# A change to a kernel

A Trainium2 kernel in Tile for eight cores. Each change is traced through the code before it is run; then its result is given, and at the end why.

## The inputs

From the reference program:

~~~python
D_MODEL = 1024
BATCH = 1
SEQ = 1024
DEPTH = 1
PLE_DIM = 256
HG_WIDTH = 512
HG_HEADS = 4
HG_DK = HG_WIDTH // HG_HEADS
HG_CHUNK = 64
AT_WIDTH = D_MODEL - HG_WIDTH
AT_HEAD_DIM = 64
AT_Q_HEADS = AT_WIDTH // AT_HEAD_DIM
AT_KV_HEADS = 2
AT_GROUP = AT_Q_HEADS // AT_KV_HEADS
WINDOW = 128
D_FF = 2816
CONV_W = 3
EPS = 1e-6
MASK_VALUE = -1e30
LB_FLOOR = 1e-30
SPLIT_SIZES = [HG_WIDTH, HG_WIDTH, HG_WIDTH, HG_WIDTH, AT_WIDTH,
               AT_KV_HEADS * AT_HEAD_DIM, AT_KV_HEADS * AT_HEAD_DIM]
IN_WIDTH = sum(SPLIT_SIZES)
kernel_name = "hymba_style_hgrn2_swa_sink_convffn_ple"
_drawn_inputs = setup_float32
def setup_float32(seed: int = 0) -> dict:
    key = jax.random.key(0)
    ks = jax.random.split(key, 20)
    f32 = jnp.float32
    nrm = lambda k, shape, s: jax.random.normal(k, shape, f32) * s
    res_scale = (2.0 * DEPTH) ** -0.5
    return {
        "x": nrm(ks[0], (BATCH, SEQ, D_MODEL), 1.0),
        "p": nrm(ks[1], (DEPTH, BATCH, SEQ, PLE_DIM), 1.0),
        "g_mix": 1.0 + nrm(ks[2], (DEPTH, D_MODEL), 0.02),
        "w_in": nrm(ks[3], (DEPTH, D_MODEL, IN_WIDTH), D_MODEL ** -0.5),
        "lb_logits": nrm(ks[4], (DEPTH, HG_WIDTH), 0.1),
        "hg_norm_g": 1.0 + nrm(ks[5], (DEPTH, HG_WIDTH), 0.02),
        "attn_sinks": nrm(ks[6], (DEPTH, AT_Q_HEADS), 0.5),
        "w_out": nrm(ks[7], (DEPTH, D_MODEL, D_MODEL), D_MODEL ** -0.5 * res_scale),
        "g_ffn": 1.0 + nrm(ks[8], (DEPTH, D_MODEL), 0.02),
        "w_up": nrm(ks[9], (DEPTH, D_MODEL, 2 * D_FF), D_MODEL ** -0.5),
        "conv_w": nrm(ks[10], (DEPTH, CONV_W, D_FF), CONV_W ** -0.5),
        "conv_b": nrm(ks[11], (DEPTH, D_FF), 0.01),
        "w_down": nrm(ks[12], (DEPTH, D_FF, D_MODEL), D_FF ** -0.5 * res_scale),
        "g_ple": 1.0 + nrm(ks[13], (DEPTH, D_MODEL), 0.02),
        "w_ple_gate": nrm(ks[14], (DEPTH, D_MODEL, D_MODEL), D_MODEL ** -0.5),
        "w_ple_up": nrm(ks[15], (DEPTH, PLE_DIM, D_MODEL), PLE_DIM ** -0.5 * res_scale),
        "g_final": 1.0 + nrm(ks[16], (D_MODEL,), 0.02),
    }
def setup_float32(seed=0):
    import zlib
    import numpy as np
    out = dict(_drawn_inputs(seed))
    spreads = {}
    factors = {'g_mix': 8.0,
     'hg_norm_g': 28.605,
     'attn_sinks': 200.0,
     'g_ffn': 5.658,
     'conv_b': 33.57,
     'g_ple': 200.0,
     'g_final': 23.358,
     'w_ple_gate': 9.067}
    for name, (base, spread) in spreads.items():
        noise = np.random.default_rng([zlib.crc32(name.encode()), seed]).standard_normal(out[name].shape)
        drawn = base * np.exp(spread * noise) if base else spread * noise
        out[name] = __import__('jax').numpy.asarray(drawn.astype(out[name].dtype))
    for name, factor in factors.items():
        out[name] = (out[name] * factor).astype(out[name].dtype)
    return out
def setup_inputs():
    return {k: jnp.asarray(v).astype(jnp.bfloat16) for k, v in setup_float32(0).items()}
~~~

## The kernel

This version passes the check below.

~~~python
from concourse import mybir
import concourse.bass as bass
from concourse.masks import make_identity
BF = mybir.dt.bfloat16
F32 = mybir.dt.float32
I32 = mybir.dt.int32
ALU = mybir.AluOpType
ACTF = mybir.ActivationFunctionType
AX = mybir.AxisListType
EPS = 1e-6
SIZES = (128, 128, 96)
WARM1 = 2
NEG = -1e30
GROUPS = [list(range(8))]
MESH = ("core_a", "core_b", "hbm")
def input_shard_spec():
    return {
        "p": (None, None, MESH, None),
        "w_down": (None, MESH, None),
        "conv_w": (None, None, MESH),
        "conv_b": (None, MESH),
    }
def kernel(tc, ins, outs):
    nc = tc.nc
    with (
        tc.sbuf_pool(name="wp", bufs=1) as wp,
        tc.sbuf_pool(name="cp", bufs=1) as cp,
        tc.sbuf_pool(name="sp", bufs=2) as sp,
        tc.psum_pool(name="ps", bufs=1) as psp,
        tc.manual_schedule(),
    ):
        body(tc, nc, ins, outs, wp, cp, sp, psp)
def body(tc, nc, ins, outs, wp, cp, sp, psp):
    V, A, P, T, SY = nc.vector, nc.scalar, nc.gpsimd, nc.tensor, nc.sync
    def bank(name, shape=(128, 512), dt=F32):
        return psp.tile(list(shape), dt, name=name, tag="b", bufs=5)
    def accbank(name, shape=(128, 512), dt=F32):
        return psp.tile(list(shape), dt, name=name, tag="acc", bufs=2)
    def big(i, name, shape=(128, 8, 512)):
        return cp.tile(list(shape), BF, name=name, tag=f"big{i}")
    def tile(name, shape, dt=F32, **kw):
        return cp.tile(list(shape), dt, name=name, **kw)
    x = ins["x"]
    w_in = ins["w_in"][0].rearrange("(k p) c -> p k c", p=128)
    wf, wq, wi, wg, waq = (big(i, n) for i, n in ((2, "wf"), (3, "wq"), (4, "wi"), (5, "wg"), (1, "waq")))
    wkv = wp.tile([128, 8, 256], BF, name="wkv", tag="w4")
    grow = tile("grow", (24, 128), BF)
    A.dma_start(out=wf[:, 0:4, :], in_=w_in[:, 0:4, 512:1024])
    for i, n in enumerate(("g_mix", "g_ffn", "g_ple")):
        A.dma_start(out=grow[i * 8:(i + 1) * 8, :], in_=ins[n][0].rearrange("(k p) -> k p", p=128))
    spid = SY.partition_id()
    xo = tile("xo", (128, 1024), BF, tag="t2e")
    xp = tile("xp", (128, 1024), BF, tag="t2d")
    SY.dma_start(out=xo[:], in_=x[0, bass.ds(spid * 128, 128), :])
    SY.dma_start(out=wf[:, 4:8, :], in_=w_in[:, 4:8, 512:1024])
    SY.dma_start(out=xp[:], in_=x[0, bass.ds(((spid + 7) % 8) * 128, 128), :])
    tab = tile("tab", (128, 8, 8))
    cm = tile("cm", (128, 8))
    wz = tile("wz", (128, 512), BF)
    V.memset(wz[:], 0.0)
    dumm = tile("dumm", (128, 1))
    V.memset(dumm[:], 0.0)
    ones_f = tile("ones_f", (128, 128))
    V.memset(ones_f[:], 1.0)
    ones_b = tile("ones_b", (128, 1), BF)
    V.memset(ones_b[:], 1.0)
    A.activation(out=dumm[:], in_=dumm[:], func=ACTF.Sigmoid)
    ident = tile("ident", (128, 128), BF)
    make_identity(nc, ident[:])
    identf = tile("identf", (128, 128))
    V.tensor_copy(out=identf[:], in_=ident[:])
    si = tile("si", (128, 32), I32)
    ti = tile("ti", (128, 32), I32)
    P.iota(si[:], pattern=[[0, 32]], base=0, channel_multiplier=1)
    P.iota(ti[:], pattern=[[1, 32]], base=0, channel_multiplier=0)
    mhalf = tile("mhalf", (128, 4))
    P.memset(mhalf[:], -0.5)
    P.memset(tab[:], 1.0)
    P.affine_select(out=tab[:], in_=tab[:], pattern=[[1, 8], [-1, 8]], compare_op=ALU.is_ge,
                    fill=0.0, base=-1, channel_multiplier=0)
    SY.dma_start(out=cm[:], in_=tab[:, bass.ds(spid, 1), :].rearrange("p a b -> p (a b)"))
    SY.dma_start(out=wq[:], in_=w_in[:, :, 0:512])
    SY.dma_start(out=wkv[:], in_=w_in[:, :, 2560:2816])
    SY.dma_start(out=wi[:], in_=w_in[:, :, 1024:1536])
    sinkb = tile("sinkb", (128, 8), BF)
    SY.dma_start(out=sinkb[:], in_=ins["attn_sinks"][0:1, :].to_broadcast([128, 8]))
    SY.dma_start(out=waq[:], in_=w_in[:, :, 2048:2560])
    SY.dma_start(out=wg[:], in_=w_in[:, :, 1536:2048])
    hgn = tile("hgn", (128, 512), BF)
    SY.dma_start(out=hgn[:], in_=ins["hg_norm_g"][0:1, :].to_broadcast([128, 512]))
    w_out = wp.tile([128, 8, 1024], BF, name="w_out")
    wov = ins["w_out"][0].rearrange("(k p) c -> p k c", p=128)
    SY.dma_start(out=w_out[:, 4:6, :], in_=wov[:, 4:6, :])
    band = tile("band", (128, 256))
    P.memset(band[:], 0.0)
    P.affine_select(out=band[:, 0:128], in_=band[:, 0:128], pattern=[[1, 128]], compare_op=ALU.is_ge,
                    fill=NEG, base=-1, channel_multiplier=-1)
    P.affine_select(out=band[:, 128:256], in_=band[:, 128:256], pattern=[[-1, 128]], compare_op=ALU.is_ge,
                    fill=NEG, base=0, channel_multiplier=1)
    attT = tile("attT", (128, 4, 128), BF)
    P.memset(attT[:], 0.0)
    sc = tile("sc", (128, 8, 64), F32, tag="t2c")
    P.memset(sc[:, 0, :], 0.0)
    xf = tile("xf", (128, 32))
    ge = tile("ge", (128, 32))
    xi = tile("xi", (128, 32), I32)
    V.tensor_single_scalar(si[:], si[:], 31, op=ALU.bitwise_and)
    V.tensor_tensor(out=xi[:], in0=si[:], in1=ti[:], op=ALU.bitwise_xor)
    V.tensor_tensor(out=ge[:], in0=ti[:], in1=si[:], op=ALU.is_ge)
    V.tensor_scalar(out=xf[:], in0=xi[:], scalar1=1.0, scalar2=None, op0=ALU.add)
    V.tensor_tensor(out=xf[:], in0=xf[:], in1=ge[:], op=ALU.mult)
    geq = tile("geq", (128, 7, 32), BF)
    for i, m in enumerate((0, 1, 2, 4, 8, 16, 32)):
        V.tensor_scalar(out=geq[:, i], in0=xf[:], scalar1=float(m + 1), scalar2=None, op0=ALU.is_ge)
    msk = tile("msk", (128, 6, 32), BF)
    V.tensor_tensor(out=msk[:], in0=geq[:, 0:6], in1=geq[:, 1:7], op=ALU.subtract)
    def warm(n, rhs):
        wb = psp.tile([128, 512], F32, name="wb", tag="wb", bufs=1)
        for _ in range(n):
            T.matmul(wb[:], lhsT=wz[:, 0:128], rhs=rhs, start=True, stop=True)
    junk = tile("junk", (128, 1024), BF)
    junk2 = tile("junk2", (128, 512), BF)
    warm(8, wz[:])
    def sumsq(src, name):
        ss = tile(name + "_ss", (128, 2))
        A.activation(out=junk[:, 0:512], in_=src[:, 0:512], func=ACTF.Square, scale=1.0 / 32.0, accum_out=ss[:, 0:1])
        V.scalar_tensor_tensor(out=junk2[:], in0=src[:, 512:1024], scalar=1.0 / 1024.0, in1=src[:, 512:1024],
                               op0=ALU.mult, op1=ALU.mult, accum_out=ss[:, 1:2])
        return ss
    def rstd(ss, name):
        r = tile(name + "_r", (128, 1))
        V.tensor_scalar(out=r[:], in0=ss[:, 0:1], scalar1=ss[:, 1:2], scalar2=EPS, op0=ALU.add, op1=ALU.add)
        P.tensor_tensor(out=r[:], in0=r[:], in1=mhalf[:, 0:1], op=ALU.pow)
        return r
    def transposed(src, name):
        tp = bank(name + "_tp", (128, 8, 128), BF)
        for k in range(8):
            T.transpose(tp[:, k, :], src[:, k * 128:(k + 1) * 128], ident[:])
        return tp
    def row_scale_pe(r, name):
        dg = sp.tile([128, 128], F32, name=name + "_dg", tag="dg")
        V.tensor_scalar(out=dg[:], in0=identf[:], scalar1=r[:, 0:1], scalar2=None, op0=ALU.mult)
        rb = accbank(name + "_rb", (128, 128))
        T.matmul(rb[:], lhsT=ones_f[:], rhs=dg[:], start=True, stop=True)
        return rb
    def row_scale_sb(rb, name):
        rbs = sp.tile([128, 128], F32, name=name + "_rbs", tag="rbs")
        V.tensor_copy(out=rbs[:], in_=rb[:])
        return rbs
    uu = tile("uu", (128, 8, 256), BF, tag="t4c")
    ug = tile("ug", (128, 2, 8, 128), F32, tag="t8c")
    def gained(tp, s):
        for k in range(8):
            A.activation(out=ug[:, s, k, :], in_=tp[:, k, :], func=ACTF.Copy, scale=gT[:, k:k + 1])
    def scaled(rbs, s, o):
        V.tensor_tensor(out=uu[:, o:o + 4, 128 * s:128 * s + 128], in0=ug[:, s, o:o + 4, :],
                        in1=rbs[:].unsqueeze(1).to_broadcast([128, 4, 128]), op=ALU.mult)
    gT = tile("gT", (128, 24))
    gps = accbank("gps", (128, 24), BF)
    T.transpose(gps[:], grow[:], ident[0:24, 0:24])
    V.tensor_copy(out=gT[:], in_=gps[:])
    sso_ = sumsq(xo, "xo")
    ro_ = rstd(sso_, "xo")
    xo_tp = transposed(xo, "xo")
    gained(xo_tp, 1)
    warm(3, wz[:])
    rbo = row_scale_pe(ro_, "xo")
    ssp_ = sumsq(xp, "xp")
    rbso = row_scale_sb(rbo, "xo")
    warm(2, wz[:])
    xp_tp = transposed(xp, "xp")
    scaled(rbso, 1, 0)
    scaled(rbso, 1, 4)
    rp_ = rstd(ssp_, "xp")
    gained(xp_tp, 0)
    def projT(ps, w, hs):
        for h in hs:
            for k in range(8):
                T.matmul(ps[:, h, :], lhsT=w[:, k, h * 128:(h + 1) * 128], rhs=uu[:, k, 128:256],
                         start=(k == 0), stop=(k == 7))
    def projN(ps, w):
        for k in range(8):
            T.matmul(ps[:], lhsT=uu[:, k, 128:256], rhs=w[:, k, :], start=(k == 0), stop=(k == 7))
    LEV = (1, 2, 4, 8, 16, 32, 64)
    QAall = tile("QAall", (128, 8, 512), BF, tag="t8a")
    KCall = tile("KCall", (128, 8, 512), BF, tag="t8b")
    QA = [QAall[:, i] for i in range(8)]
    KC = [KCall[:, i] for i in range(8)]
    psf = bank("psf", (128, 4, 128))
    projT(psf, wf, range(4))
    rbp = row_scale_pe(rp_, "xp")
    psq = bank("psq", (128, 4, 128))
    projT(psq, wq, range(4))
    f = tile("f", (128, 512), F32, tag="t2a")
    psf2 = psf[:].rearrange("p h t -> p (h t)")
    A.activation(out=f[:], in_=psf2, func=ACTF.Sigmoid)
    A.activation(out=KC[0], in_=psf2, func=ACTF.Sigmoid, scale=-1.0)
    wkd = tile("wkd", (128, 8, 2, 128), BF, tag="wkd")
    for o in (0, 64):
        P.tensor_copy(out=wkd[:, :, :, o:o + 64], in_=wkv[:, :, 0:128].rearrange("p k (g d) -> p k g d", g=2))
    fb = tile("fb", (128, 1))
    bandb = tile("bandb", (128, 2, 256), BF)
    V.tensor_scalar(out=fb[:], in0=cm[:, 0:1], scalar1=-1.0, scalar2=-NEG, op0=ALU.add, op1=ALU.mult)
    for i in range(2):
        V.tensor_scalar(out=bandb[:, i, 0:128], in0=band[:, 0:128], scalar1=fb[:, 0:1], scalar2=None, op0=ALU.add)
        V.tensor_copy(out=bandb[:, i, 128:256], in_=band[:, 128:256])
    V.tensor_scalar(out=f[:], in0=f[:], scalar1=1e-30, scalar2=None, op0=ALU.add)
    TT = {1: f}
    def decay(m):
        nb = 512 // (2 * m)
        tv = TT[m][:, 0:2 * nb].rearrange("p (n two) -> p n two", two=2)
        TT[2 * m] = tile(f"TN{m}", (128, nb))
        V.tensor_tensor(out=TT[2 * m][:], in0=tv[:, :, 0], in1=tv[:, :, 1], op=ALU.mult)
    rbsp = row_scale_sb(rbp, "xp")
    for m in (1, 2):
        decay(m)
    scaled(rbsp, 0, 0)
    scaled(rbsp, 0, 4)
    psq2 = psq[:].rearrange("p h t -> p (h t)")
    sq = sp.tile([128, 512], F32, name="sq", tag="sg_")
    A.activation(out=sq[:], in_=psq2, func=ACTF.Sigmoid)
    q0b = tile("q0b", (128, 512), BF)
    V.tensor_tensor(out=q0b[:], in0=psq2, in1=sq[:], op=ALU.mult)
    V.tensor_tensor(out=QA[0], in0=q0b[:], in1=f[:], op=ALU.mult)
    psl = [bank("pslA", (128, 4, 4, 32)), None]
    def small_level(i, qt, kt):
        pa = psl[i // 4]
        for h in range(4):
            for b in range(4):
                c0 = h * 128 + b * 32
                T.matmul(pa[32 * b:32 * b + 32, i % 4, h, :], lhsT=kt[:, c0:c0 + 32], rhs=qt[:, c0:c0 + 32],
                         start=True, stop=True, tile_position=(0, 32 * b))
    def level(i, tasks=()):
        m = LEV[i]
        nb = 512 // (2 * m)
        view = lambda t: t.rearrange("p (n two m) -> p n two m", two=2, m=m)
        qo, qn, ko, kn = view(QA[i]), view(QA[i + 1]), view(KC[i]), view(KC[i + 1])
        tv = TT[m][:, 0:2 * nb].rearrange("p (n two) -> p n two", two=2)
        t0 = tv[:, :, 0].unsqueeze(2).to_broadcast([128, nb, m])
        t1 = tv[:, :, 1].unsqueeze(2).to_broadcast([128, nb, m])
        n0 = nb // 4
        V.tensor_tensor(out=qn[:, :, 1, :], in0=qo[:, :, 1, :], in1=t0, op=ALU.mult)
        V.tensor_tensor(out=kn[:, 0:n0, 0, :], in0=ko[:, 0:n0, 0, :], in1=t1[:, 0:n0], op=ALU.mult)
        P.tensor_tensor(out=kn[:, n0:nb, 0, :], in0=ko[:, n0:nb, 0, :], in1=t1[:, n0:nb], op=ALU.mult)
        A.activation(out=kn[:, :, 1, :], in_=ko[:, :, 1, :], func=ACTF.Copy)
        A.activation(out=qn[:, :, 0, :], in_=qo[:, :, 0, :], func=ACTF.Copy)
    level(0)
    decay(4)
    psk = bank("psk", (128, 2, 256))
    for g in range(2):
        for k in range(8):
            T.matmul(psk[:, g, :], lhsT=wkd[:, k, g, :], rhs=uu[:, k, :], start=(k == 0), stop=(k == 7))
    small_level(0, q0b[:], KC[0])
    small_level(1, QA[0], KC[0])
    psi = bank("psi")
    projN(psi, wi)
    for i in range(1, 7):
        level(i)
        if i < 5:
            decay(LEV[i + 2])
    small_level(2, QA[1], KC[1])
    small_level(3, QA[2], KC[2])
    psa = bank("psa", (128, 4, 128))
    projT(psa, waq, range(4))
    vN = tile("vN", (128, 512), BF)
    A.activation(out=vN[:], in_=psi[:], func=ACTF.Copy)
    kT = tile("kT", (128, 2, 256), BF)
    A.activation(out=kT[:], in_=psk[:], func=ACTF.Copy)
    aqT = tile("aqT", (128, 4, 128), BF)
    A.activation(out=aqT[:], in_=psa[:], func=ACTF.Copy, scale=0.125)
    sA = tile("sA", (128, 6, 4, 32), BF)
    A.copy(out=sA[:, 0:4], in_=psl[0][:])
    psl[1] = bank("pslB", (128, 4, 4, 32))
    pa = psl[1]
    small_level(4, QA[3], KC[3])
    small_level(5, QA[4], KC[4])
    for h in range(4):
        for b in (0, 64):
            c0 = h * 128 + b
            T.matmul(pa[b:b + 32, 2, h, :], lhsT=KC[5][:, c0:c0 + 32], rhs=QA[5][:, c0 + 32:c0 + 64],
                     start=True, stop=True, tile_position=(0, b))
    send = tile("send", (128, 8, 33))
    sendb = send[:].bitcast(BF)
    V.tensor_copy(out=send[:, :, 32].rearrange("p (h two) -> p h two", two=2),
                  in_=TT[128][:].unsqueeze(2).to_broadcast([128, 4, 2]))
    tk = bank("tk", (128, 4, 128), BF)
    for h in range(4):
        T.transpose(tk[:, h, :], KC[7][:, h * 128:(h + 1) * 128], ident[:])
    kN = tile("kN", (128, 4, 128), BF)
    V.tensor_copy(out=kN[:], in_=tk[:])
    pa64 = accbank("pa64", (64, 4, 64))
    for h in range(4):
        c0 = h * 128
        T.matmul(pa64[:, h, :], lhsT=KC[6][:, c0:c0 + 64], rhs=QA[6][:, c0 + 64:c0 + 128], start=True, stop=True)
    warm(1, wz[:])
    pst = bank("pst", (128, 4, 128))
    for h in range(4):
        T.matmul(pst[:, h, :], lhsT=kN[:, h, :], rhs=vN[:, h * 128:(h + 1) * 128], start=True, stop=True)
    A.copy(out=sA[:, 4:6], in_=psl[1][:, 0:2])
    V.tensor_copy(out=sendb[:, :, 0:64], in_=pst[:].rearrange("p h (two v) -> p (h two) v", two=2))
    rec1 = tile("rec1", (128, 8, 33))
    rec1b = rec1[:].bitcast(BF)
    send2 = tile("send2", (128, 8, 64), BF)
    rec2 = tile("rec2", (128, 8, 64), BF)
    crow = tile("crow", (4, 352), BF)
    pin = tile("pin", (128, 256), BF)
    wua = wp.tile([128, 8, 352], BF, name="wua")
    wub = wp.tile([128, 8, 352], BF, name="wub")
    w_up = ins["w_up"][0].rearrange("(k p) c -> p k c", p=128)
    mx = tile("mx", (128, 8))
    nmx = tile("nmx", (128, 8))
    sume = tile("sume", (128, 8))
    es = tile("es", (128, 8))
    rs = tile("rs", (128, 8))
    nsink = tile("nsink", (128, 8))
    V.tensor_scalar(out=nsink[:].rearrange("p (g h i) -> p g h i", g=2, h=2),
                    in0=sinkb[:].rearrange("p (g i h) -> p g h i", g=2, i=2), scalar1=-1.0, scalar2=None, op0=ALU.mult)
    yT = tile("yT", (128, 8, 128), BF)
    pr_sb = tile("pr_sb", (128, 8, 256), BF, tag="t4a")
    pT = tile("pT", (128, 8, 2, 128), BF, tag="t4b")
    av = tile("av", (128, 2, 128), BF)
    scs = {}
    def scores(g, hh):
        s_ = bank(f"sc{g}{hh}", (128, 2, 256))
        T.matmul(s_[:], lhsT=ident[:], rhs=bandb[:], start=True, stop=False)
        for i in range(2):
            T.matmul(s_[:, i, :], lhsT=aqT[64 * hh:64 * hh + 64, 2 * g + i, :],
                     rhs=kT[64 * hh:64 * hh + 64, g, :], start=False, stop=(i == 1))
        scs[g, hh] = s_
    def softmax(g, hh):
        b2 = slice(4 * g + 2 * hh, 4 * g + 2 * hh + 2)
        V.tensor_reduce(out=mx[:, b2], in_=scs[g, hh][:], axis=AX.X, op=ALU.max)
        V.scalar_tensor_tensor(out=nmx[:, b2], in0=mx[:, b2], scalar=-1.0, in1=nsink[:, b2],
                               op0=ALU.mult, op1=ALU.min)
        for i in range(2):
            h, sl = 4 * g + 2 * i + hh, 4 * g + 2 * hh + i
            A.activation(out=pr_sb[:, h, :], in_=scs[g, hh][:, i, :], func=ACTF.Exp,
                         bias=nmx[:, sl:sl + 1], accum_out=sume[:, sl:sl + 1])
    def sinks(g):
        g4 = slice(4 * g, 4 * g + 4)
        V.tensor_tensor(out=es[:, g4], in0=nmx[:, g4], in1=nsink[:, g4], op=ALU.subtract)
        A.activation(out=es[:, g4], in_=es[:, g4], func=ACTF.Exp)
    def normalized(g):
        g4 = slice(4 * g, 4 * g + 4)
        V.tensor_tensor(out=sume[:, g4], in0=sume[:, g4], in1=es[:, g4], op=ALU.add)
        V.reciprocal(out=rs[:, g4].rearrange("p (i h) -> p i h", i=2),
                     in_=sume[:, g4].rearrange("p (h i) -> p i h", h=2))
        for h in range(4 * g, 4 * g + 4):
            V.tensor_scalar(out=pr_sb[:, h, :], in0=pr_sb[:, h, :], scalar1=rs[:, h:h + 1], scalar2=None, op0=ALU.mult)
    def probsT(g):
        tps = bank("tps", (128, 4, 2, 128), BF)
        for hh in range(4):
            for s in range(2):
                T.transpose(tps[:, hh, s, :], pr_sb[:, g * 4 + hh, s * 128:(s + 1) * 128], ident[:])
        V.tensor_copy(out=pT[:, 4 * g:4 * g + 2], in_=tps[:, 0:2])
        A.copy(out=pT[:, 4 * g + 2:4 * g + 4], in_=tps[:, 2:4])
    def values(g):
        for hh in range(4):
            h = 4 * g + hh
            o = 64 * (h % 2)
            for s in range(2):
                T.matmul(pvb[o:o + 64, h // 2, :], lhsT=av[:, s, 64 * g:64 * g + 64], rhs=pT[:, h, s, :],
                         start=(s == 0), stop=(s == 1), tile_position=(0, o))
    with tc.collective(replica_groups=GROUPS, shared_outs=[rec1[:], rec2[:]], sems=2) as cc:
        n = cc.remote_dma_broadcast_einops(rec1[:], send[:], remote_sem=cc.sems[0], rearrange="R p S f -> S p R f")
        P.memset(w_out[:, 6, 0:2], 0.0)
        SY.dma_start(out=w_out[:, 6:8, :], in_=wov[:, 6:8, :])
        P.memset(w_out[:, 0, 0:2], 0.0)
        SY.dma_start(out=w_out[:, 0:2, :], in_=wov[:, 0:2, :])
        P.tensor_tensor(out=sA[:], in0=sA[:], in1=msk[:].unsqueeze(2).to_broadcast([128, 6, 4, 32]), op=ALU.mult)
        P.tensor_tensor(out=sA[:, 0:3], in0=sA[:, 0:3], in1=sA[:, 3:6], op=ALU.add)
        P.tensor_tensor(out=sA[:, 0], in0=sA[:, 0], in1=sA[:, 1], op=ALU.add)
        for g in range(2):
            for hh in range(2):
                scores(g, hh)
        psg = bank("psg")
        projN(psg, wg)
        psv = accbank("psv", (128, 2, 128))
        for s in range(2):
            for k in range(8):
                T.matmul(psv[:, s, :], lhsT=uu[:, k, 128 * s:128 * s + 128], rhs=wkv[:, k, 128:256],
                         start=(k == 0), stop=(k == 7))
        softmax(0, 0)
        softmax(0, 1)
        sinks(0)
        th = sp.tile([128, 512], F32, name="th", tag="sg_")
        for b in (0, 64):
            A.copy(out=attT[b:b + 32, :, b + 32:b + 64], in_=pa[b:b + 32, 2])
        A.copy(out=attT[0:64, :, 64:128], in_=pa64[:])
        A.activation(out=th[:], in_=psg[:], func=ACTF.Tanh, scale=0.5)
        cc.wait_inc(cc.sems[0], n, acquire=[rec1[:]])
        V.tensor_copy(out=sc[:, 1, :], in_=rec1b[:, 0, 0:64])
        for j in range(1, 7):
            V.scalar_tensor_tensor(out=sc[:, j + 1, :], in0=sc[:, j, :], scalar=rec1[:, j, 32:33],
                                   in1=rec1b[:, j, 0:64], op0=ALU.mult, op1=ALU.add)
        V.tensor_copy(out=send2[:], in_=sc[:])
        n = cc.remote_dma_broadcast_einops(rec2[:], send2[:], remote_sem=cc.sems[1], rearrange="R p S f -> S p R f")
        P.memset(w_out[:, 2, 0:2], 0.0)
        for b in range(4):
            b32 = slice(32 * b, 32 * b + 32)
            P.tensor_tensor(out=attT[b32, :, b32], in0=sA[b32, 0], in1=sA[b32, 2], op=ALU.add)
        gg = tile("gg", (128, 512), F32, tag="t2b")
        P.tensor_tensor(out=gg[:], in0=th[:], in1=hgn[:], op=ALU.mult)
        P.tensor_tensor(out=gg[:], in0=gg[:], in1=hgn[:], op=ALU.add)
        SY.dma_start(out=w_out[:, 2:4, :], in_=wov[:, 2:4, :])
        SY.dma_start(out=crow[0:3, :], in_=ins["conv_w"][0])
        SY.dma_start(out=crow[3:4, :], in_=ins["conv_b"][0:1, :])
        SY.dma_start(out=pin[:], in_=ins["p"][0, 0])
        SY.dma_start(out=wua[:], in_=w_up[:, :, bass.ds(spid * 352, 352)])
        cc.wait_inc(cc.sems[1], n, acquire=[rec2[:]])
    softmax(1, 0)
    softmax(1, 1)
    sinks(1)
    PC = (2, 2, 4)
    hTb = [bank(f"hT{i}", (128, nk, 128)) for i, nk in enumerate(PC)]
    hT = [b_[:, i, :] for b_, nk in zip(hTb, PC) for i in range(nk)]
    for b_, nk in zip(hTb, PC):
        T.matmul(b_[:], lhsT=wz[:, 0:128], rhs=wz[:, 0:128 * nk], start=True, stop=False)
    for d in range(8):
        T.matmul(hT[d], lhsT=xo[:, d * 128:(d + 1) * 128], rhs=ident[:], start=False, stop=False)
    normalized(0)
    V.tensor_copy(out=av[:], in_=psv[:])
    po = accbank("po", (128, 4, 128))
    for h in range(4):
        T.matmul(po[:, h, :], lhsT=attT[:, h, :], rhs=vN[:, h * 128:(h + 1) * 128], start=True, stop=False)
        T.matmul(po[:, h, :], lhsT=QA[7][:, h * 128:(h + 1) * 128], rhs=rec2[:, 2 * h:2 * h + 2, :],
                 start=False, stop=True)
    t1_ = tile("t1_", (128, 512), BF)
    y = tile("y", (128, 512), BF)
    sso = tile("sso", (128, 4))
    ro = tile("ro", (128, 4))
    for h in range(4):
        A.activation(out=junk[:, 0:128], in_=po[:, h, :], func=ACTF.Square, scale=128 ** -0.5, accum_out=sso[:, h:h + 1])
    pvb = accbank("pvb", (128, 4, 128))
    probsT(0)
    V.tensor_scalar(out=ro[:], in0=sso[:], scalar1=EPS, scalar2=None, op0=ALU.add)
    P.tensor_tensor(out=ro[:], in0=ro[:], in1=mhalf[:, 0:4], op=ALU.pow)
    normalized(1)
    V.scalar_tensor_tensor(out=t1_[:], in0=po[:].rearrange("p h v -> p (h v)"), scalar=0.5, in1=gg[:],
                           op0=ALU.mult, op1=ALU.mult)
    values(0)
    probsT(1)
    for h in range(4):
        V.tensor_scalar(out=y[:, h * 128:(h + 1) * 128], in0=t1_[:, h * 128:(h + 1) * 128], scalar1=ro[:, h:h + 1],
                        scalar2=None, op0=ALU.mult)
    values(1)
    A.copy(out=yT[:, 4:8, :], in_=pvb[:])
    ty = bank("ty", (128, 4, 128), BF)
    for k in range(4):
        T.transpose(ty[:, k, :], y[:, k * 128:(k + 1) * 128], ident[:])
    V.tensor_copy(out=yT[:, 0:4, :], in_=ty[:])
    A.activation(out=dumm[:], in_=dumm[:], func=ACTF.Silu)
    KP = [(0, 0), (0, 1), (1, 0), (1, 1), (2, 0), (2, 1), (2, 2), (2, 3)]
    u2 = [tile(f"u2_{o}", (128, nk, 128), BF) for o, nk in enumerate(PC)]
    uab = big(0, "uab", (128, 2, 8, 256))
    ua = [uab[:, 0], uab[:, 1], big(1, "ua2")[:]]
    h1t = tile("h1t", (128, 2, 1024), F32, tag="t8c")
    h1Ts, h1 = h1t[:, 0].rearrange("p (k t) -> p k t", k=8), h1t[:, 1]
    sqb = tile("sqb", (128, 8, 128), BF, tag="t2c")
    rball = tile("rball", (128, 8, 128), F32, tag="t4c")
    wd = [wp.tile([s, 1024], BF, name=f"wd{j}") for j, s in enumerate(SIZES)]
    wpu = wp.tile([128, 2, 1024], BF, name="wpu", tag="w4")
    wpg_v = ins["w_ple_gate"][0].rearrange("(k p) c -> p k c", p=128)
    wpg = [big(4 + o, f"wpg{o}", (128, 4, 1024)) for o in range(2)]
    gfin = tile("gfin", (128, 1024), BF, tag="t2d")
    def up_mm(ps, w, j, rh, ks):
        s = SIZES[j]
        for k in ks:
            o, i = KP[k]
            T.matmul(ps[:], lhsT=w[:, k, j * 128:j * 128 + s],
                     rhs=ua[o].rearrange("p r (i t) -> p r i t", t=128)[:, 4 * rh:4 * rh + 4, i, :],
                     start=(k == 0), stop=(k == 7))
    with tc.collective(replica_groups=GROUPS, shared_outs=[uab[:], ua[2], rball[:]], sems=4) as cc:
        ns = []
        def ag(o, dst, src):
            ns.append(cc.remote_dma_broadcast_einops(dst, src, remote_sem=cc.sems[o], repeat="R p f -> S p R f"))
        d0 = 0
        for o, nk in enumerate(PC):
            for d in range(d0, d0 + nk):
                for k in (4, 5, 6, 7, 0, 1, 2, 3):
                    T.matmul(hT[d], lhsT=w_out[:, k, d * 128:(d + 1) * 128], rhs=yT[:, k, :],
                             start=False, stop=(k == 3 and d == d0 + nk - 1))
            src = hTb[o][:]
            V.tensor_tensor(out=u2[o][:], in0=src,
                            in1=gT[:, 8 + d0:8 + d0 + nk].unsqueeze(2).to_broadcast([128, nk, 128]), op=ALU.mult)
            A.activation(out=sqb[:, d0:d0 + nk, :], in_=src, func=ACTF.Square, scale=1.0 / 32.0)
            ag(o, ua[o], u2[o][:].rearrange("p k t -> p (k t)"))
            d0 += nk
        P.memset(wub[:, 0, 0:2], 0.0)
        SY.dma_start(out=wub[:], in_=w_up[:, :, bass.ds(spid * 352 + 2816, 352)])
        for i, (lo, nk) in enumerate(((0, 2), (2, 2), (4, 4))):
            A.copy(out=h1Ts[:, lo:lo + nk, :], in_=hTb[i][:])
        for o, dst in enumerate(ua):
            cc.wait_inc(cc.sems[o], ns[o], acquire=[dst])
        warm(WARM1, wz[:])
        pss = [bank("psu", (SIZES[j], 512)) for j in range(3)]
        for j in range(2):
            up_mm(pss[j], wua, j, 0, (0, 1))
        msb = accbank("msb", (128, 1))
        for k in range(8):
            T.matmul(msb[:], lhsT=sqb[:, k, :], rhs=ones_b[:], start=(k == 0), stop=(k == 7))
        r1 = tile("r1", (128, 1))
        V.tensor_scalar(out=r1[:], in0=msb[:], scalar1=EPS, scalar2=None, op0=ALU.add)
        P.tensor_tensor(out=r1[:], in0=r1[:], in1=mhalf[:, 0:1], op=ALU.pow)
        up_mm(pss[2], wua, 2, 0, (0, 1))
        rb1 = row_scale_sb(row_scale_pe(r1, "r1"), "r1")
        ag(3, rball[:], rb1[:])
        P.memset(wd[0][:, 0:2], 0.0)
        for j, s in enumerate(SIZES):
            SY.dma_start(out=wd[j][:], in_=ins["w_down"][0, j * 128:j * 128 + s, :])
        SY.dma_start(out=wpu[:], in_=ins["w_ple_up"][0].rearrange("(k p) c -> p k c", p=128))
        for o in range(2):
            SY.dma_start(out=wpg[o][:], in_=wpg_v[:, 4 * o:4 * o + 4, :])
        SY.dma_start(out=gfin[:], in_=ins["g_final"][:].unsqueeze(0).to_broadcast([128, 1024]))
        cc.wait_inc(cc.sems[3], ns[3], acquire=[rball[:]])
    pu = tile("pu", (128, 1024), BF, tag="t2b")
    apad = [tile(f"apad{j}", (s, 1026), BF) for j, s in enumerate(SIZES)]
    for j, s in enumerate(SIZES):
        P.memset(apad[j][:, 0:2], 0.0)
    hid = [[tile(f"hid{j}_{rh}", (s, 512), BF) for rh in range(2)] for j, s in enumerate(SIZES)]
    rbf = rball[:].rearrange("p r t -> p (r t)")
    gls = {}
    gla = tile("gla", (128, 3, 512), F32, tag="t8b")
    cvs = {}
    def conv_a(ps, j, rh):
        s, c = SIZES[j], 512 * rh
        V.tensor_tensor(out=apad[j][:, 2 + c:2 + c + 512], in0=ps[:], in1=rbf[0:s, c:c + 512], op=ALU.mult)
        cv = sp.tile([128, 512], F32, name="cv", tag="cc_")
        A.activation(out=cv[0:s], in_=apad[j][:, 2 + c:514 + c], func=ACTF.Identity, scale=cT[0:s, j, 2:3],
                     bias=cT[0:s, j, 3:4])
        cvs[j] = cv
    def conv_b(j, rh):
        s, c = SIZES[j], 512 * rh
        cv = cvs[j]
        V.scalar_tensor_tensor(out=cv[0:s], in0=apad[j][:, 1 + c:513 + c], scalar=cT[0:s, j, 1:2],
                               in1=cv[0:s], op0=ALU.mult, op1=ALU.add)
        V.scalar_tensor_tensor(out=cv[0:s], in0=apad[j][:, c:512 + c], scalar=cT[0:s, j, 0:1],
                               in1=cv[0:s], op0=ALU.mult, op1=ALU.add)
        sg_ = sp.tile([128, 512], F32, name="sg_", tag="sg_")
        A.activation(out=sg_[0:s], in_=cv[0:s], func=ACTF.Silu)
        gl = gla[0:s, j, :]
        P.tensor_tensor(out=gl, in0=sg_[0:s], in1=rbf[0:s, c:c + 512], op=ALU.mult)
        gls[j] = gl
    def gated(ps, j, rh):
        V.tensor_tensor(out=hid[j][rh][:], in0=gls[j], in1=ps[:], op=ALU.mult)
    for j in range(3):
        up_mm(pss[j], wua, j, 0, (2, 3))
    cT = tile("cT", (128, 3, 4))
    for j, s in enumerate(SIZES):
        cps = accbank("cps", (128, 4), BF)
        T.transpose(cps[0:s, :], crow[:, j * 128:j * 128 + s], ident[0:4, 0:4])
        V.tensor_copy(out=cT[0:s, j, :], in_=cps[0:s, :])
    pTt = tile("pTt", (128, 2, 128), BF)
    tpp = accbank("tpp", (128, 2, 128), BF)
    for k in range(2):
        T.transpose(tpp[:, k, :], pin[:, k * 128:(k + 1) * 128], ident[:])
    V.tensor_copy(out=pTt[:], in_=tpp[:])
    hN = accbank("hN")
    for d in range(4):
        T.transpose(hN[:, d * 128:(d + 1) * 128], h1Ts[:, d, :], identf[:])
    A.copy(out=h1[:, 0:512], in_=hN[:])
    for j in range(3):
        up_mm(pss[j], wua, j, 0, (4, 5, 6, 7))
    hN = accbank("hN")
    for d in range(4):
        T.transpose(hN[:, d * 128:(d + 1) * 128], h1Ts[:, 4 + d, :], identf[:])
    A.copy(out=h1[:, 512:1024], in_=hN[:])
    conv_a(pss[0], 0, 0)
    conv_a(pss[1], 1, 0)
    conv_b(0, 0)
    conv_a(pss[2], 2, 0)
    conv_b(1, 0)
    conv_b(2, 0)
    for j in range(3):
        ps = bank("psu", (SIZES[j], 512))
        up_mm(ps, wub, j, 0, range(8))
        gated(ps, j, 0)
    for j in range(3):
        ps = bank("psu", (SIZES[j], 512))
        up_mm(ps, wua, j, 1, range(8))
        conv_a(ps, j, 1)
        conv_b(j, 1)
    for nh in range(2):
        ps = accbank("pspu")
        for k in range(2):
            T.matmul(ps[:], lhsT=pTt[:, k, :], rhs=wpu[:, k, nh * 512:(nh + 1) * 512], start=(k == 0), stop=(k == 1))
        A.copy(out=pu[:, nh * 512:(nh + 1) * 512], in_=ps[:])
    for j in range(3):
        ps = bank("psu", (SIZES[j], 512))
        up_mm(ps, wub, j, 1, range(8))
        gated(ps, j, 1)
    KT = (3, 2, 2, 1)
    K0 = (0, 3, 5, 7)
    hh = tile("hh", (128, 2, 1024), F32, tag="t8a")
    h2, hg3 = hh[:, 0], hh[:, 1]
    ssq = tile("ssq", (128, 4))
    pt_, rt_ = [], []
    for lst, o, nm in ((pt_, 2, "part"), (rt_, 0, "rec")):
        b0, b1 = (big(o + i, f"{nm}{i}", (128, 4096)) for i in range(2))
        for t, lo, nk in ((b0, 0, 3), (b1, 0, 2), (b1, 2048, 2), (b0, 3072, 1)):
            lst.append(t[:, lo:lo + 1024 * nk].rearrange("p (s f) -> p s f", s=8))
    part, rec = pt_, rt_
    u3 = tile("u3", (128, 8, 128), BF, tag="t2a")
    h1g = tile("h1g", (128, 128))
    V.tensor_scalar(out=h1g[:], in0=h1Ts[:, 7, :], scalar1=gT[:, 23:24], scalar2=None, op0=ALU.mult)
    gate = [accbank(f"gate{nh}") for nh in range(2)]
    A.activation(out=dumm[:], in_=dumm[:], func=ACTF.Sigmoid)
    def rsum(q):
        c = slice(K0[q] * 128, (K0[q] + KT[q]) * 128)
        ps = bank("psr", (128, 128 * KT[q]))
        for r in range(8):
            T.matmul(ps[:], lhsT=ident[:], rhs=rec[q][:, r, :], start=(r == 0), stop=(r == 7))
        V.tensor_tensor(out=h2[:, c], in0=ps[:], in1=h1[:, c], op=ALU.add)
        A.activation(out=junk[:, c], in_=h2[:, c], func=ACTF.Square, scale=1.0 / 32.0, accum_out=ssq[:, q:q + 1])
    def rtrans(q):
        n = KT[q]
        tp = bank("u3t", (128, n, 128))
        for i in range(n):
            k = K0[q] + i
            T.transpose(tp[:, i, :], h2[:, k * 128:(k + 1) * 128], identf[:])
        V.tensor_tensor(out=u3[:, K0[q]:K0[q] + n, :], in0=tp[:],
                        in1=gT[:, 16 + K0[q]:16 + K0[q] + n].unsqueeze(2).to_broadcast([128, n, 128]), op=ALU.mult)
    def rgate(q):
        for k in range(K0[q], K0[q] + KT[q]):
            for nh in range(2):
                T.matmul(gate[nh][:], lhsT=u3[:, k, :], rhs=wpg[k // 4][:, k % 4, nh * 512:(nh + 1) * 512],
                         start=(k == 0), stop=(k == 7))
    with tc.collective(replica_groups=GROUPS, shared_outs=[*rec], sems=4) as cc:
        ns = []
        for q in range(4):
            w = 128 * KT[q]
            per = 512 // w
            for i0 in range(0, 8, per):
                ps = bank("psd", (128, per, w))
                for i in range(per):
                    rb = i0 + i
                    for j in range(3):
                        T.matmul(ps[:, i, :], lhsT=hid[j][rb // 4][:, (rb % 4) * 128:(rb % 4 + 1) * 128],
                                 rhs=wd[j][:, K0[q] * 128:K0[q] * 128 + w], start=(j == 0), stop=(j == 2))
                (A.copy if (i0 // per) % 2 else V.tensor_copy)(out=part[q][:, i0:i0 + per, :], in_=ps[:])
            ns.append(cc.remote_dma_broadcast_einops(rec[q], part[q], remote_sem=cc.sems[q],
                                                     rearrange="R p S f -> S p R f"))
        for q in range(4):
            cc.wait_inc(cc.sems[q], ns[q], acquire=[rec[q]])
        rsum(0)
        rsum(1)
        rtrans(0)
        rsum(2)
        rgate(0)
        rtrans(1)
        l3 = bank("l3", (128, 128))
        for r in range(8):
            T.matmul(l3[:], lhsT=rec[3][:, r, :], rhs=ident[:], start=(r == 0), stop=(r == 7))
        V.scalar_tensor_tensor(out=u3[:, 7, :], in0=l3[:], scalar=gT[:, 23:24], in1=h1g[:], op0=ALU.mult, op1=ALU.add)
        rsum(3)
        rgate(1)
        rtrans(2)
        rgate(2)
        rgate(3)
    def rstd_sum(parts, n, name):
        r = tile(name, (128, 1))
        V.tensor_scalar(out=r[:], in0=parts[:, 0:1], scalar1=parts[:, 1:2], scalar2=EPS, op0=ALU.add, op1=ALU.add)
        for i in range(2, n):
            V.tensor_tensor(out=r[:], in0=r[:], in1=parts[:, i:i + 1], op=ALU.add)
        P.tensor_tensor(out=r[:], in0=r[:], in1=mhalf[:, 0:1], op=ALU.pow)
        return r
    r2 = rstd_sum(ssq, 4, "r2")
    h3 = tile("h3", (128, 1024), F32, tag="t4a")
    gt = tile("gt", (128, 1024), BF, tag="t4b")
    ss3 = tile("ss3", (128, 2))
    hv = [slice(nh * 512, (nh + 1) * 512) for nh in range(2)]
    for c, nh in zip(hv, range(2)):
        A.activation(out=gt[:, c], in_=gate[nh][:], func=ACTF.Sigmoid, scale=r2[:, 0:1])
    for c, nh in zip(hv, range(2)):
        V.tensor_tensor(out=gt[:, c], in0=gt[:, c], in1=pu[:, c], op=ALU.mult)
        V.tensor_tensor(out=h3[:, c], in0=h2[:, c], in1=gt[:, c], op=ALU.add)
        A.activation(out=junk[:, c], in_=h3[:, c], func=ACTF.Square, scale=1.0 / 32.0, accum_out=ss3[:, nh:nh + 1])
        if nh == 0:
            P.tensor_tensor(out=hg3[:, c], in0=h3[:, c], in1=gfin[:, c], op=ALU.mult)
    r3 = rstd_sum(ss3, 2, "r3")
    fint = tile("fint", (128, 2, 512), BF, tag="t2e")
    fin = [fint[:, o] for o in range(2)]
    fa = [big(2 + o, f"fa{o}") for o in range(2)]
    V.tensor_tensor(out=hg3[:, hv[1]], in0=h3[:, hv[1]], in1=gfin[:, hv[1]], op=ALU.mult)
    A.activation(out=fin[0], in_=hg3[:, hv[0]], func=ACTF.Copy, scale=r3[:, 0:1])
    V.tensor_scalar(out=fin[1], in0=hg3[:, hv[1]], scalar1=r3[:, 0:1], scalar2=None, op0=ALU.mult)
    out_v = outs[0][0].rearrange("(r p) d -> p r d", p=128)
    with tc.collective(replica_groups=GROUPS, shared_outs=[fa[0][:], fa[1][:]], sems=2) as cc:
        ns = []
        for o in range(2):
            ns.append(cc.remote_dma_broadcast_einops(fa[o][:], fin[o], remote_sem=cc.sems[o], repeat="R p f -> S p R f"))
        for o in range(2):
            cc.wait_inc(cc.sems[o], ns[o], acquire=[fa[o][:]])
            SY.dma_start(out=out_v[:, :, o * 512:(o + 1) * 512], in_=fa[o][:])
~~~

## The check

Each version is built for the chip and then run in the instruction-level simulator with its race detector on. The run must end, and the outputs must be finite and agree with the reference within bounds. A version can fail by a data race, a semaphore race, a deadlock, NaN or inf, wrong values, a read of memory that it has not written, or a refusal by the build. The simulator fills memory that was never written with NaN and refuses most reads of bytes that still belong to an earlier tile. Tile gives a tile its slot at its first write; tiles of one tag take their slots in the order in which the code first writes them, while other ready work may be reordered; a deadlock over slots is found when the kernel is built. The race detector takes semaphore waits and drains, with what follows from them, as order. Queue order serves between TensorE's matmuls and transposes, except in the row-tile case below; on another engine it does not order a compute instruction's write after an earlier compute instruction's read, whatever the distance. It also counts as data races, when nothing orders them, two engines on one PSUM bank and 32-partition quadrant, reads included; two matmuls from different row tiles of one tiling mode into one bank and quadrant; and two Pool instructions in which different Q7 cores both read or both write the same 16 partitions, the cores being counted from each operand's start partition. A wait on an engine's compute instruction covers its earlier compute instructions. Most reads of SBUF or PSUM bytes last written under another tensor's name are refused, padding included.

## Change 1, to the kernel above

~~~diff
--- before.py
+++ after.py
@@ -1,5 +1,6 @@
 from concourse import mybir
 import concourse.bass as bass
+from concourse.libnrt import PhysicalAddress, get_dma_mask_from_physical, logical_to_physical_core_id
 from concourse.masks import make_identity
 BF = mybir.dt.bfloat16
 F32 = mybir.dt.float32
@@ -686,9 +687,18 @@
     V.tensor_scalar(out=fin[1], in0=hg3[:, hv[1]], scalar1=r3[:, 0:1], scalar2=None, op0=ALU.mult)
     out_v = outs[0][0].rearrange("(r p) d -> p r d", p=128)
     with tc.collective(replica_groups=GROUPS, shared_outs=[fa[0][:], fa[1][:]], sems=2) as cc:
-        ns = []
+        for arm in tc.SwitchCoreId([mybir.EngineType.Pool]):
+            rank = arm.logical % 8
+            to = logical_to_physical_core_id(arm.logical - rank, arm.node_id_4, trn_type="TRN2")
+            pa = PhysicalAddress.from_phys(to, node_id=arm.node_id_4)
+            for o in range(2):
+                cc.remote_dma(fa[o][:, rank, :], fin[o], remote_sem=cc.sems[o], pid=pa.pnc, routing_id=pa.rid,
+                              dma_engine_mask=get_dma_mask_from_physical(int(arm) % 128, to))
+            if rank == 0:
+                total = sum(get_dma_mask_from_physical(
+                    logical_to_physical_core_id(arm.logical + i, arm.node_id_4, trn_type="TRN2"), to).bit_count()
+                    for i in range(8))
+                for o in range(2):
+                    cc.wait_inc(cc.sems[o], total, acquire=[fa[o][:]])
         for o in range(2):
-            ns.append(cc.remote_dma_broadcast_einops(fa[o][:], fin[o], remote_sem=cc.sems[o], repeat="R p f -> S p R f"))
-        for o in range(2):
-            cc.wait_inc(cc.sems[o], ns[o], acquire=[fa[o][:]])
             SY.dma_start(out=out_v[:, :, o * 512:(o + 1) * 512], in_=fa[o][:])
~~~

### Trace

1. The diff, in order.
 - Import hunk: brings in `PhysicalAddress`, `get_dma_mask_from_physical` and `logical_to_physical_core_id`. It touches no buffer.
 - Last collective, `ns = []` removed: a `tc.SwitchCoreId([mybir.EngineType.Pool])` takes its place, with one arm per core. Each arm issues `cc.remote_dma(fa[o][:, rank, :], fin[o], ...)` for o = 0, 1, on `cc.sems[0]` and `cc.sems[1]`.
 - Inside `if rank == 0:`, `total` is computed and `cc.wait_inc(cc.sems[o], total, acquire=[fa[o][:]])` is issued for both o.
 - The broadcast loop and the unconditional `cc.wait_inc(cc.sems[o], ns[o], acquire=[fa[o][:]])` go away.
 - The output `SY.dma_start(...)` stays in the closing loop, outside the switch.
 - No pool tag, tile shape or PSUM bank changes.

2. Shapes of the new send. `fa[o]` is `big(2 + o, f"fa{o}")`, shape (128, 8, 512) bf16, tags `big2` and `big3`. `fa[o][:, rank, :]` is (128, 512). `fin[o]` is `fint[:, o]`, (128, 512) bf16. The dtypes and counts match, 1024 bytes per partition on each side. The rank index runs from 0 to 7 within a dimension of 8, so no send goes out of bounds.

3. Where does each send go? `rank = arm.logical % 8` and `to` is built from `arm.logical - rank`.
 - Arm 0: rank 0, to logical 0, slot 0 (a send to itself).
 - Arm 3: rank 3, to logical 0, slot 3.
 - Arm 7: rank 7, to logical 0, slot 7.

 All eight sends for each o therefore land on one core, the group's first. Slots 0 to 7 of `fa[o]` there are each written once, so two senders never meet on the same bytes. The removed form, `repeat="R p f -> S p R f"`, filled `fa` on all eight cores. That difference is the main thing to follow.

4. The semaphore count on rank 0. `total` sums `bit_count()` of the mask from sender i to `to`, for i = 0 to 7, while each send uses `get_dma_mask_from_physical(int(arm) % 128, to)`. In the rank 0 arm, `arm.logical + i` names the eight cores of the group, so the sum takes one term per sender. Does each send increment by exactly the number of bits in its mask? The Trainium skill's DMA page says a completion semaphore counts the participating engines, each posting +1 after its own data, with the sequencer filling up to 16 for hardware-generated ones; it does not say what `remote_dma` with a mask posts. The definition of that call is not printed, so this remains open. The two halves use separate semaphores, so an increment for o = 1 cannot stand in for one of o = 0.

5. Is the source safe? `fin[0]` is written by ScalarE and `fin[1]` by VectorE before the collective, and both are read by the Pool-issued send. Tile sees `fin[o]` as an input of the call. `fint` has tag `t2e` and nothing reuses it afterwards, so no later write can overtake the send.

6. Can a peer write into rank 0's `fa` too early? The slots of `fa` previously held `part`, since `b0` and `b1` for `part` are `big(2)` and `big(3)`. Rank 0 reads those bytes as the source of its own partial-sum sends. `shared_outs=[fa[0][:], fa[1][:]]` is unchanged and still declares both destinations to the collective. How the entry handshake is built is not printed, but no line of it moves in this diff.

7. On rank 0, is the output DMA ordered after the arrival? `wait_inc(..., acquire=[fa[o][:]])` runs on Pool inside the arm and names `fa[o]`. `SY.dma_start(..., in_=fa[o][:])` reads that tile after the switch. Tile generates the edge from the acquiring instruction to the reader. On this core the read covers eight slots, all arrived. Nothing in the printed lines breaks this.

8. Now arm 3 on its own core. It issues two sends towards core 0. The test `if rank == 0:` is false, so there is no `wait_inc` and no acquire of `fa[0]` or `fa[1]`. No sender has this core as `to`. The arm ends, and execution goes on to `for o in range(2): SY.dma_start(out=out_v[:, :, o * 512:(o + 1) * 512], in_=fa[o][:])`. That line is not inside the switch or under any rank test, so core 3 runs it as well.

9. Question: does anything else write `fa` on core 3 before that read? The name is created at `fa = [big(2 + o, f"fa{o}") for o in range(2)]`, followed by the collective. The only writes of `fa` are the remote sends, all aimed at core 0. No memset or copy targets it. The bytes in `big2` and `big3` on core 3 were last written by `(A.copy if (i0 // per) % 2 else V.tensor_copy)(out=part[q][:, i0:i0 + per, :], ...)`, under the names `part0` and `part1`. (128, 4096) bf16 is 8192 bytes per partition, the same as (128, 8, 512), so `fa` covers exactly the old partial sums.

10. What follows? The output DMA on core 3 reads 8192 bytes per partition of `fa0` that hold another tile's data. The check refuses most reads of bytes last written under another tensor's name. If such a read were let through, the output on seven cores would be bf16 partial down-projection sums, finite and unrelated to the reference. The same holds for ranks 1, 2, 4, 5, 6 and 7. In the old code each core's own `wait_inc` with acquire stood before the DMA; the removal leaves seven cores with no such line and no arriving data.

11. Could this be a hang or a race instead? Cores 1 to 7 no longer wait, so they cannot hang there. On those cores nobody writes `fa` concurrently, so the read has no remote writer to race. Deadlock on core 0 would require the unprinted increment to differ from `bit_count()`, which no printed line shows.

12. Weighing. The gather to core 0 looks consistent in slots and semaphores. The certain fault is the unguarded output DMA on the other seven cores, which depends on no schedule. The refused read comes before any comparison of outputs. Wrong values rank second, if stale bytes were tolerated; a build refusal of the switch inside the collective is a remoter chance. The forecast is a read of memory still holding another tile's data.

Verdict before the run: it reads memory that it has not written, or goes out of bounds (chance of passing: 7 in 100).

### Result

The version read memory that it had not written, or went out of bounds.

~~~text
concourse.bass_interp.WorkerFailure: Worker process crashed during simulation: 2 (exit code 1), 3 (exit code 1), 4 (exit code 1), 5 (exit code 1), 6 (exit code 1), 7 (exit code 1), 8 (exit code 1)
Worker 2 raised RuntimeError: Attempt to read data for sbuf tensor fa0_1428 (id: 151) accessed memory that's potentially conflicting with
- part0_1172 (line 41, id: 139)
(The other workers' errors are in this exception's `raised`, and on stderr.)
~~~

## Trying a fix

Step 10 found it: workers 2 to 8 are the seven receiverless cores, and worker 2's `fa0_1428` (id 151) still holds `part0_1172` (line 41, id 139). The store of both halves must move into the rank 0 arm, issued from Pool, the only engine the switch lists.

~~~diff
--- before.py
+++ after.py
@@ -701,4 +701,3 @@
                 for o in range(2):
                     cc.wait_inc(cc.sems[o], total, acquire=[fa[o][:]])
-        for o in range(2):
-            SY.dma_start(out=out_v[:, :, o * 512:(o + 1) * 512], in_=fa[o][:])
+                    P.dma_start(out=out_v[:, :, o * 512:(o + 1) * 512], in_=fa[o][:])
~~~

Only the core that receives all eight slots now reads `fa[0]` and `fa[1]`, after that arm's count, so the stale read is gone from the other seven. The new risks are a check that wants the output from every core, a send count that differs from `total`, and a plain DMA inside the Pool arm that the build may refuse. Both sends precede the first wait, so the waits add no cycle. Passing looks more likely than not. Chance of passing: 72 in 100.

The patched version passed the check.

The run confirms that a store on the first core alone is accepted; the patched version was not run on a chip. It cures the fault: no core without arrivals reads `fa`. It gives up an output written by the other seven cores, and the store's issue from SP. "The store of both halves must move into the rank 0 arm" is too strong: a rank-guarded store after the join would serve too.

## Why change 1 failed

The check's text gives the rule: most reads of bytes last written under another tensor's name are refused, this store's among them. Before the change, the broadcast filled `fa` on every core, and each core's store waited for its arrivals. The missing `wait_inc` is not the cause: the join pads the count, but padding brings no data. A chip (not run) keeps no tile names and would store stale sums on seven cores; whether anyone consumes those copies is not printed.

The trace in hindsight. Steps 3 and 8 to 10 decided it, and they hold.
Step 7 is false in "runs on Pool inside the arm" and in "the edge from the acquiring instruction": `wait_inc` only declares the count and executes nothing, and this core's later reads and writes of `fa` wait for it.
Step 11 is false in "Cores 1 to 7 no longer wait": in the failing version the join pads their count to the largest, so the store after it waits for that, without data.
Step 4's doubt about `total` and step 6's doubt, a peer writing over a source of `part`, are settled for the simulator by the patched version, which keeps the sends, the sum and the place of `fa` and passes.

To carry over. When an all-core broadcast becomes a gather to one core, check every read of the receive tile that still runs on all cores: a padded wait supplies no data, and a freshly named tile over a reused tag then holds another tile's bytes.
